# A change to a kernel

A Trainium2 kernel in raw Bass. Each change is traced through the code before it is run; then its result is given, and at the end why.

## The inputs

From the reference program:

~~~python
D_MODEL = 1024
BATCH = 1
SEQ = 512
DEPTH = 1
N_HEADS = 16
HEAD_DIM = 64
N_KV = 4
HPG = N_HEADS // N_KV
ATTN_DIM = N_HEADS * HEAD_DIM
KV_DIM = N_KV * HEAD_DIM
CMP_BLOCK = 32
CMP_STRIDE = 16
CMP_HIDDEN = 256
SEL_BLOCK = 64
N_SEL = 16
WINDOW = 512
Q_BLOCK = 128
FORCE_BONUS = 1e4
LRU_WIDTH = 1024
LRU_BLOCKS = 16
LRU_BW = LRU_WIDTH // LRU_BLOCKS
CONV_W = 4
LRU_C = 8.0
D_FF = -(-8 * D_MODEL // 768) * 256
IN_DIM = ATTN_DIM + 6 * KV_DIM + 3 * N_HEADS + 2 * LRU_WIDTH + 2 * D_MODEL
EPS = 1e-6
DEPTH_2 = 2
CHUNK = 64
QBLK = 128
POOL_WIDTH = D_MODEL
POOL_GROUPS = 4
POOL_GROUP = POOL_WIDTH // POOL_GROUPS
POOL_WINDOWS = (2, 4, 8, 16)
DIFF_QK_DIM = 128
DIFF_V_DIM = 2 * DIFF_QK_DIM
DIFF_HEADS = D_MODEL // DIFF_V_DIM
DIFF_QK_WIDTH = DIFF_HEADS * 2 * DIFF_QK_DIM
DIFF_V_WIDTH = DIFF_HEADS * DIFF_V_DIM
ROT_DIM = DIFF_QK_DIM // 4
ROPE_THETA = 500000.0
N_BRANCHES = 2
IN_WIDTH = POOL_WIDTH + 2 * DIFF_QK_WIDTH + DIFF_V_WIDTH + N_BRANCHES * D_MODEL
def setup_inputs(seed=0):
    out = dict(first_inputs(seed))
    for name, value in second_inputs(seed + 1).items():
        if name != "x":
            out[name + "_2"] = value
    return out
def setup_inputs(seed=0):
    import zlib
    import numpy as np
    out = dict(_drawn_inputs(seed))
    spreads = {}
    factors = {'norm1_g': 4.325,
     'q_norm_g': 8.0,
     'k_norm_g': 8.0,
     'cmp_pos_k': 8.0,
     'cmp_b1_k': 8.0,
     'cmp_b2_k': 21.795,
     'cmp_b1_v': 23.353,
     'cmp_b2_v': 8.0,
     'lru_ba': 8.0,
     'lru_bi': 8.0,
     'norm2_g': 3.099,
     'norm1_g_2': 2.991,
     'q_norm_g_2': 7.037,
     'k_norm_g_2': 6.734,
     'lam_k1_2': 3.096,
     'subln_g_2': 35.154,
     'pool_scale_2': 5.596,
     'norm2_g_2': 3.45}
    for name, (base, spread) in spreads.items():
        noise = np.random.default_rng([zlib.crc32(name.encode()), seed]).standard_normal(out[name].shape)
        drawn = base * np.exp(spread * noise) if base else spread * noise
        out[name] = __import__('jax').numpy.asarray(drawn.astype(out[name].dtype))
    for name, factor in factors.items():
        out[name] = (out[name] * factor).astype(out[name].dtype)
    return out
~~~

## The kernel

This version passes the check below. Parts that the changes do not touch are left out, as marked.

~~~python
from contextlib import ExitStack
import numpy as np
import concourse.bass as bass
from concourse import mybir
F32 = mybir.dt.float32
F32R = mybir.dt.float32r
ALU = mybir.AluOpType
ACT = mybir.ActivationFunctionType
AX = mybir.AxisListType
P = 128
T = 512
TT = T // P
D = 1024
KT = D // P
EPS = 1e-6
HEADS, HD, GROUPS = 16, 64, 4
# ... lines 17 to 19 left out
FT = DFF // P
# ... lines 21 to 34 left out
L_WO, L_GU, L_DN, C_LAYER = np.cumsum([52, 8, SEVEN * QUADS, 24]).tolist()
# ... lines 36 to 38 left out
U_WO, U_GU, U_DN, T_LAYER = np.cumsum([56, 8, 0, 8]).tolist()
def products_of(q):
    return (A11, S1, A12, S2, S4, A22, S3) if q == 0 else (A11, S1, S2, S4, A12, A22, S3)
def place_of(q, x):
# ... lines 43 to 49 stand in the diff
    units += [("g", 0, 0), ("g", 0, 1), ("p", HEADS2 - 1)]
    return units + [("g", m, x) for m in range(1, KT) for x in range(2)]
def query_chunk(n):
    return C_Q2 + n - 2 if n > 1 else (C_Q0, C_Q1)[n]
# ... lines 54 to 69 left out
CONST = {}
_at = 0
for _name, _n in (("ident", P), ("ones", P), ("blk", P), ("dist", T), ("cdist", TT * 32),
# ... lines 73 to 95 left out
def constants():
    c = np.zeros((P, CONST_N), np.float32)
    p = np.arange(P)[:, None]
    c[:, CONST["ident"]] = np.eye(P)
# ... lines 100 to 127 left out
        self.sem, self.names = sem, {x: i for i, x in enumerate(names)}
# ... lines 129 to 142 left out
def build(nc, a, out):
    with ExitStack() as ctx:
# ... lines 145 to 157 left out
        xT = keep(KT, T)
# ... lines 159 to 168 left out
        acc = keep(T)
# ... lines 170 to 278 left out
        yout = pl(TT, D)
# ... lines 280 to 294 left out
        psA = pb("psA", 2, T)
        psB = pb("psB", 5, T)
        psO = pb("psO", T)
        psS, psT = psB[:, 0:2, :], psB[:, 2:5, :]
# ... lines 299 to 313 left out
        ident, ones, blk = con[:, CONST["ident"]], con[:, CONST["ones"]], con[:, CONST["blk"]]
# ... lines 315 to 328 left out
        res_act = steps("residual_scalar", ["hi", "square"])
        res_dve = steps("residual_vector", ["lo", "sum"])
# ... lines 331 to 432 left out
        ou_act = steps("output_copied", ["all"])
# ... lines 434 to 466 left out
        def _(sp):
# ... lines 468 to 491 left out
            def rows(dst, r0, src, cols=slice(0, P)):
                n = src.shape[0]
                sp.dma_start(dst[r0:r0 + n, cols], src).then_inc(p_in, 16)
                done[0] += 1
            def vec(name, l=0):
                return a[name][l].rearrange("(r p) -> r p", p=P)
            for key, name in (("n1", "norm1_g"), ("n2", "norm2_g"), ("cb", "conv_b"), ("ba", "lru_ba"), ("bi", "lru_bi"),
                              ("lam", "lru_lambda"), ("b1k", "cmp_b1_k"), ("b1v", "cmp_b1_v")):
                rows(prow, PAR[key].start, vec(name))
            rows(prow, PAR["cw"].start, a["conv_w"][0].rearrange("k o (m p) -> (k o m) p", p=P))
            for half in range(2):
                cols = slice(half * HD, (half + 1) * HD)
                rows(prow, PAR["qg"].start, a["q_norm_g"], cols)
                rows(prow, PAR["kg"].start, a["k_norm_g"][0], cols)
                rows(prow, PAR["b2k"].start, a["cmp_b2_k"], cols)
            for key, name in (("posk", "cmp_pos_k"), ("posv", "cmp_pos_v")):
                rows(prow, PAR[key].start, a[name][0].rearrange("(j l) d -> j (l d)", l=2))
            for l in range(LAYERS):
                for key, name in (("n1", "norm1_g_2"), ("n2", "norm2_g_2"), ("ps", "pool_scale_2"), ("qg", "q_norm_g_2"),
                                  ("kg", "k_norm_g_2"), ("sub", "subln_g_2")):
                    rows(prow2, l * PAR2_N + PAR2[key].start, vec(name, l))
                for j, name in enumerate(("lam_q1_2", "lam_k1_2", "lam_q2_2", "lam_k2_2")):
                    rows(prow2, l * PAR2_N + PAR2["lam"].start + j, vec(name, l))
# ... lines 515 to 593 left out
            with sp.Fori(0, LAYERS) as l:
# ... lines 595 to 600 left out
                def head(x, n, j):
                    c = CHUNK2[x, n, j]
                    col = D * ("uqkv".index(x)) + n * V2
                    load(c0 + c, c % RAW, [(b, 0, wi2[:, bass.ds(l * KT + (4 * j + 2 * b), 2), col:col + V2]) for b in range(2)], head_rows, settle=True)
# ... lines 605 to 608 left out
                    c = CHUNK2["p", g]
                    load(c0 + c, c % RAW, [(2 * k, 2 * k + 2, pw2[:, bass.ds(l * 8 + (g * 2 + k), 1), :, :].squeeze(1)) for k in range(2)], settle=True)
                def query_key(n):
# ... lines 612 to 618 stand in the diff
                    head("v", 0, j)
                for n in range(HEADS2 - 1):
                    query_key(n + 1)
# ... lines 622 to 624 left out
                    for j in range(2):
                        head("v", n + 1, j)
# ... lines 627 to 635 left out
        def _(pool):
# ... lines 637 to 660 left out
            def query_lo(n, hd):
                rows = slice(hd * HD, (hd + 1) * HD)
# ... lines 663 to 668 left out
                pool.wait_ge(qi_act.sem, qi_act.at(n, f"head{hd}"))
                q = query_pair(n, hd)
                nc.gpsimd.tensor_tensor(q[rows, 1, :], h_t[rows, :], hi_f(q[rows, 0, :]), ALU.subtract).then_inc(ql_pool.sem, 1)
                pool.wait_ge(ql_pool.sem, ql_pool.at(n, f"lo{hd}"))
            def head_added(j):
# ... lines 674 to 676 left out
                pool.wait_ge(oa_pool.sem, oa_pool.at(j, "units"))
# ... lines 678 to 727 left out
            def quads(c, g, loads, stage, n):
# ... lines 729 to 739 left out
                def sum_high(q):
# ... lines 741 to 746 left out
                    if q == 0:
                        pool.wait_ge(res_dve.sem, res_dve.at(n + 7))
# ... lines 749 to 783 left out
        def tail_pe(pe, chunk, free, proj, norm, split_by, c0, t0, src, ready, k, n, g, x0, stage, f0):
            for w in range(8):
                proj(c0 + w, t0 + w, w, lambda h, kt: src[:, h, kt, :], None if w else ready, slot=slots_wo[w])
# ... lines 787 to 790 left out
            banks = {A11: psA[:, 0, :], S1: psT[:, 1, :], A12: psA[:, 0, :], S4: psT[:, 1, :], S2: psA[:, 1, :], A22: psT[:, 2, :], S3: psA[:, 1, :]}
# ... lines 792 to 804 left out
            for q in range(QUADS):
                for x in products_of(q):
                    if x == A11 and q:
                        pe.wait_ge(fs_dve.sem, fs_dve.at(g + (q - 1), "g1"))
                    elif x == A11:
                        pe.wait_ge(drained.sem, drained.at(t0 + 6))
                        pe.wait_ge(res_dve.sem, res_dve.at(n + 6, "lo"))
                    elif x == S1 and q:
                        pe.wait_ge(fs_dve.sem, fs_dve.at(g + (q - 1), "g2"))
                    elif x == S1:
                        pe.wait_ge(res_dve.sem, res_dve.at(n + 6))
                    elif x == S2 and q:
                        pe.wait_ge(fs_dve.sem, fs_dve.at(g + (q - 1), "h2"))
                    elif x == S2:
                        pe.wait_ge(res_dve.sem, res_dve.at(n + 7))
# ... lines 820 to 833 left out
            def down(i, m, first):
                free(t1 + i * 2 + m)
                for q in range(3):
                    s = 3 * m + q
                    rows = min(KT, FT - q * KT)
# ... lines 839 to 851 left out
        def attention_pe(pe, three, ahead, compress, hidden_transposes, second_layer, compressed_norm):
# ... lines 853 to 858 left out
                        pe.wait_ge(cm_dve.sem, cm_dve.at(n - 2, "add"))
# ... lines 860 to 864 left out
            def query_sums(n):
                pe.wait_ge(qs_act.sem, qs_act.at(n))
                mm(psA[:, n % 2, :], blk, h_sq[:, :], start=True, stop=True).then_inc(q_pe.sem, 1)
# ... lines 868 to 871 left out
            def scores(U, xs):
# ... lines 873 to 875 left out
                for x in xs:
# ... lines 877 to 882 left out
                    two(psS[:, x % 2, 0:w], lambda h: query_pair(n, hd)[:, h, qt * P:(qt + 1) * P], ks[:, br, n // 4, hd, 0:w]).then_inc(us_pe.sem, 1)
# ... lines 884 to 984 left out
        def _(pe):
# ... lines 986 to 1012 left out
            def norm(k, n):
                pe.wait_ge(res_dve.sem, res_dve.at(n))
                mm(psO[:, :], ones, acc[:, :], start=True, stop=True).then_inc(nm_pe.sem, 1)
            def headnorm(n, sums, w=T, squares=h_sq):
                pe.wait_ge(hn_act.sem, hn_act.at(n, "square"))
                mm(psO[:, 0:w], sums, squares, start=True, stop=True).then_inc(hn_pe.sem, 1)
# ... lines 1019 to 1051 left out
            for f in range(KT):
# ... lines 1053 to 1056 left out
                for t in range(TT):
                    i = nc.tensor.transpose(psA[:, f % 2, t * P:(t + 1) * P], xin[:, t, f * P:(f + 1) * P], ident)
                i.then_inc(su_pe.sem, 1)
            for s in range(4):
                proj(C_KV + s, T_KV + s, s, ready=None if s else lambda kt: pe.wait_ge(res_dve.sem, res_dve.at(kt)))
# ... lines 1062 to 1064 left out
            nc.tensor.transpose(psS[:, 1, 0:PAR_N], prow[0:PAR_N, :], con[0:PAR_N, 0:PAR_N]).then_inc(su_pe.sem, 1)
            nc.tensor.transpose(psS[:, 1, 256:256 + 2 * PAR2_N], prow2[0:2 * PAR2_N, :],
# ... lines 1067 to 1073 left out
            def gate_products():
                pe.wait_ge(cg_dve.sem, cg_dve.at(0, "gw_lo"))
                for kt in range(KT):
                    i = three(psS[0:48, 0, :], lambda h: gw[:, h, kt, :], lambda h: xg[:, h, kt, :], kt == 0, kt == KT - 1)
                i.then_inc(cg_pe.sem, 1)
            def v_transposes(n):
# ... lines 1080 to 1083 left out
                for t in range(TT):
                    i = nc.tensor.transpose(psT[:, n % 3, t * P:(t + 1) * P], kvraw[:, r, t * P:(t + 1) * P], ident)
# ... lines 1086 to 1123 left out
            def hidden_transposes(kv):
                pe.wait_ge(hr_dve.sem, hr_dve.at(kv))
                pe.wait_ge(cg_act.sem, cg_act.at(0))
                for m in range(2):
                    i = nc.tensor.transpose(hidden_bank(kv, m), hraw[:, kv, m * P:(m + 1) * P], ident)
# ... lines 1129 to 1152 left out
            def lru_products(m):
                pe.wait_ge(lf_dve.sem, lf_dve.at(m, "w1"))
                for w in range(2):
                    i = three(psS[:, w, :], lambda h: bd[:, h, w, :], lambda h: xcr[:, h, :], True, True)
# ... lines 1157 to 1175 left out
            with pe.Fori(0, LAYERS) as l:
                c0, t0 = l * C_LAYER + C_B2, l * T_LAYER + T_B2
                n0 = l * HEADS2
                def take(i):
                    if i < 2:
                        pe.wait_ge(drained.sem, drained.at(t0 + (i - 2)))
                    elif i >= 4:
                        pe.wait_ge(drained.sem, drained.at(t0 + (i - 4)))
# ... lines 1184 to 1186 left out
                def rows(x, n, j, kts=range(4), ready=None):
                    c, t = CHUNK2[x, n, j], TILE2[x, n]
                    if kts[0] == 0:
                        weights(c)
                        if j == 0:
                            take(t)
                            take(t + 1)
                    w = slots2[c % 3]
                    for k in kts:
                        kt = 4 * j + k
                        if ready is not None:
                            ready(kt)
                        for q in range(TT):
                            for m, (xh, wh) in enumerate(((0, 0), (0, 1), (1, 0))):
                                i = mm(ring(t + q // 2)[:, q % 2 * V2:(q % 2 + 1) * V2], xg[:, xh, kt, q * P:(q + 1) * P],
                                       w[:, wh, k * V2:(k + 1) * V2], start=kt == 0 and q % 2 == 0 and m == 0,
                                       stop=kt == KT - 1 and q % 2 == 1 and m == 2, skip_group_check=True)
                    if kts[-1] == 3:
                        i.then_inc(used.sem, 1)
# ... lines 1206 to 1225 left out
                def rows_transposes(n, x, b):
                    r = (n0 + n) * 4 + (2 * "qk".index(x) + b)
# ... lines 1228 to 1232 left out
                    for c in range(2):
                        for q in range(2):
                            i = nc.tensor.transpose(psO[:, (2 * c + q) * P:(2 * c + q + 1) * P], qn[:, b, (2 * q + c) * P:(2 * q + c + 1) * P], ident)
# ... lines 1236 to 1241 stand in the diff
                pe.wait_ge(ly_dve.sem, ly_dve.at(l, "products"))
                mm(psT[:, 0, 0:2], ones, small[:, 32:34], start=True, stop=True).then_inc(ly_pe.sem, 1)
# ... lines 1244 to 1250 stand in the diff
                columns(("u", 0), range(4))
                rows_transposes(0, "q", 1)
                columns(("u", 0), range(4, KT))
# ... lines 1254 to 1256 left out
                rows("v", 0, 0)
                rows_transposes(0, "k", 1)
                rows("v", 0, 1)
                for h in range(HEADS2 - 1):
                    n = n0 + h
                    scores2(n, 0, (0, 1))
                    rows("q", h + 1, 0, (0, 1))
                    scores2(n, 0, (2, 3))
                    rows("q", h + 1, 0, (2, 3))
                    scores2(n, 1, (0, 1))
                    rows("q", h + 1, 1, (0, 1))
                    scores2(n, 1, (2, 3))
                    rows("q", h + 1, 1, (2, 3))
                    rows("k", h + 1, 0)
                    rows("k", h + 1, 1, (0, 1))
                    rows_transposes(h + 1, "q", 0)
                    rows("k", h + 1, 1, (2, 3))
# ... lines 1274 to 1282 left out
                    rows("v", h + 1, 0)
                    sums2(n)
                    rows("v", h + 1, 1)
# ... lines 1286 to 1306 left out
                        columns(("g", m, x))
                tail_pe(pe, chunk, free, proj, norm, split_by, c0 + L_WO, t0 + U_WO, mix2, split_by(m2_dve, l * KT), l * 2 + 3, l * 16 + 24, l * QUADS + QUADS, l * 4 + 4, l + 1, l * (QUADS - 1) + (QUADS - 1))
            pe.wait_ge(drained.sem, drained.at(T_B2 + LAYERS * T_LAYER - 1))
            for t in range(TT):
                if t >= 2:
                    pe.wait_ge(ou_act.sem, ou_act.at(t - 2))
                for f in range(KT):
                    i = nc.tensor.transpose((psT, psS)[t % 2][:, f // 4, f % 4 * P:(f % 4 + 1) * P], xT[:, f, t * P:(t + 1) * P], ident)
                i.then_inc(ou_pe.sem, 1)
        @block.vector
        def _(dve):
            v = nc.vector
            count = [0]
            def link(i):
                i.then_inc(su_dve.sem, 1)
                count[0] += 1
                dve.wait_ge(su_dve.sem, count[0])
            def drain(c, t, s, dst):
                dve.wait_ge(used.sem, used.at(c))
                v.scalar_tensor_tensor(dst, psA[:, s % 2, :], -0.5, c_rs[:, :], ALU.mult, ALU.mult).then_inc(drained.sem, 1)
            def flat(b):
                return b[:, :, :, :].rearrange("p h k t -> p h (k t)")
            def residual(n, m, s, gain, add, c=None):
                x = xT[:, :, :].rearrange("p k t -> p (k t)")[:, bass.ds(m * T, T)]
                g2 = flat(xg)
                if add:
                    dve.wait_ge(used.sem, used.at(c))
                    v.tensor_tensor(x, x, psA[:, s, :], ALU.add).then_inc(drained.sem, 1)
                dve.wait_ge(res_act.sem, res_act.at(n, "hi"))
                v.scalar_tensor_tensor(g2[:, 1, bass.ds(m * T, T)], x, gain, hi_f(g2[:, 0, bass.ds(m * T, T)]),
                                       ALU.mult, ALU.subtract).then_inc(res_dve.sem, 1)
                if add is False and n:
                    dve.wait_ge(res_dve.sem, res_dve.at(n - 1))
                dve.wait_ge(res_act.sem, res_act.at(n, "square"))
                v.tensor_tensor(acc[:, :], acc[:, :], psT[:, 1 + s, :], ALU.add).then_inc(res_dve.sem, 1)
            def norm(k):
                dve.wait_ge(nm_act.sem, nm_act.at(k))
                v.scalar_tensor_tensor(n_b[:, :], psO[:, :], D * EPS, n_r2[:, :], ALU.add, ALU.mult).then_inc(nm_dve.sem, 1)
                dve.wait_ge(nm_dve.sem, nm_dve.at(k, "newton"))
                v.scalar_tensor_tensor(c_rs[:, :], n_b[:, :], 3.0, n_r0[:, :], ALU.subtract, ALU.mult).then_inc(nm_dve.sem, 1)
                v.memset(acc[:, :], 0.0).then_inc(nm_dve.sem, 1)
                dve.wait_ge(nm_dve.sem, nm_dve.at(k))
                settled(dve)
            def headnorm(n, src, gain, los, dim, w=T):
# ... lines 1351 to 1355 left out
                v.scalar_tensor_tensor(h_t[:, 0:w], src, gain, n_b[:, 0:w], ALU.mult, ALU.mult).then_inc(hn_dve.sem, 1)
                for part, rows, cols, dst, hi in los:
                    dve.wait_ge(hn_act.sem, hn_act.at(n, part))
                    v.tensor_tensor(dst, h_t[rows, cols], hi_f(hi), ALU.subtract).then_inc(hn_dve.sem, 1)
            def pcol(name, i=0):
                return par[:, PAR[name].start + i:PAR[name].start + i + 1]
            def setup_copy(f):
                dve.wait_ge(su_pe.sem, 2 + f)
                v.tensor_copy(xT[:, f, :], psA[:, f % 2, :]).then_inc(drained.sem, 1)
            v.memset(small[:, 60:61], EPS).then_inc(eps_in.sem, 1)
            link(v.memset(acc[:, :], 0.0))
# ... lines 1367 to 1371 left out
            for f in range(KT):
                if f + 1 < KT:
                    setup_copy(f + 1)
                residual(f, f, f % 2, pcol("n1", f), False)
# ... lines 1376 to 1392 left out
            def parameters():
                dve.wait_ge(su_pe.sem, KT + 3)
                link(v.tensor_copy(par[:, KT:], psS[:, 1, KT:PAR_N]))
                link(v.tensor_copy(par2[:, 0:2 * PAR2_N], psS[:, 1, 256:256 + 2 * PAR2_N]))
# ... lines 1397 to 1410 left out
            def gate_rows():
                dve.wait_ge(cg_pe.sem, cg_pe.at(0, "gates"))
                v.scalar_tensor_tensor(gsc[0:48, :], psS[0:48, 0, :], -0.5, c_rs[0:48, :], ALU.mult, ALU.mult).then_inc(cg_dve.sem, 1)
# ... lines 1414 to 1484 left out
            def query_newton(n):
                dve.wait_ge(qr_act.sem, qr_act.at(n))
                v.scalar_tensor_tensor(n_b[:, :], psA[:, n % 2, :], HD * EPS, n_r2[:, :], ALU.add, ALU.mult).then_inc(q_dve.sem, 1)
# ... lines 1488 to 1493 left out
            def maxima(U, xs):
                n, hd, o = U // 4, U % 4 // 2, 32 * (U % 2)
                dve.wait_ge(b_pool.sem, b_pool.at(n, f"head{hd}"))
                if U >= 2:
                    dve.wait_ge(ut_pe.sem, ut_pe.at(U - 2))
                for x in xs:
# ... lines 1500 to 1502 left out
                    v.tensor_tensor_reduce(out=Pm[:, U % 2, P_AT[qt]:P_AT[qt] + w], in0=bias[:, hd, T - w:T],
                                           in1=psS[:, x % 2, 0:w], scale=1.0, scalar=3e38, op0=ALU.add,
# ... lines 1505 to 1517 left out
            def scaled(U):
# ... lines 1519 to 1521 left out
                if U >= 2:
                    dve.wait_ge(oa_pool.sem, oa_pool.at(U // 2 - 1, "units" if U % 2 else "parts"))
# ... lines 1524 to 1536 left out
                dve.wait_ge(cm_dve.sem, cm_dve.at(n, "add"))
# ... lines 1538 to 1549 left out
            def c_lo(n):
                dve.wait_ge(ch_act2.sem, ch_act2.at(n))
                v.tensor_tensor(PTc[1][0:HD, :], psA[0:HD, (n + 1) % 2, :], hi_f(PTc[0][0:HD, :]), ALU.subtract).then_inc(cl_dve.sem, 1)
# ... lines 1553 to 1661 left out
            def lru_lo(m):
# ... lines 1663 to 1665 left out
                for b in range(2):
                    rows = slice(b * HD, (b + 1) * HD)
                    dve.wait_ge(lf_act.sem, lf_act.at(m, f"w{b}"))
                    v.tensor_tensor(bd[rows, 1, :, rows], lruw[rows, :, m, :], hi_f(bd[rows, 0, :, rows]), ALU.subtract).then_inc(lf_dve.sem, 1)
# ... lines 1670 to 1728 left out
            link(v.memset(acc[:, :], 0.0))
# ... lines 1730 to 1747 left out
            def tail_dve(c0, t0, k, n, of, gain1):
# ... lines 1749 to 1751 left out
                def added(m):
                    dve.wait_ge(used.sem, used.at(c0 + m))
                    v.tensor_tensor(xT[:, m, :], xT[:, m, :], psA[:, m % 2, :], ALU.add).then_inc(drained.sem, 1)
                def squares_added(m):
                    dve.wait_ge(res_act.sem, res_act.at(n + m, "square"))
                    v.tensor_tensor(acc[:, :], acc[:, :], psT[:, 1 + m % 2, :], ALU.add).then_inc(res_dve.sem, 1)
                def even_operands(j):
                    dve.wait_ge(res_act.sem, res_act.at(n + 2 * j, "hi"))
# ... lines 1760 to 1762 left out
                    v.tensor_tensor(xe[:, 1, 0:2, j, :], even2[:, 0:T].rearrange("p (u t) -> p u t", u=2), hi_f(xe[:, 0, 0:2, j, :]), ALU.subtract).then_inc(res_dve.sem, 1)
                def odd_operands(j):
                    dve.wait_ge(res_act.sem, res_act.at(n + 2 * j + 1, "hi"))
# ... lines 1766 to 1772 left out
                def odd_lo(j):
                    dve.wait_ge(xo_act.sem, xo_act.at(x0 + j))
                    dve.wait_ge(xo_dve.sem, xo_dve.at(x0 + j, "t3"))
                    v.tensor_tensor(other[:, 1, :, j, :], odd_high.rearrange("p (u t) -> p u t", u=4), hi_f(other[:, 0, :, j, :]), ALU.subtract).then_inc(res_dve.sem, 1)
# ... lines 1777 to 1783 left out
                def lo(q, x):
# ... lines 1785 to 1789 left out
                    if q or x in (S2, S4, S3):
                        dve.wait_ge(wc_act.sem, wc_act.at(p0 + (5 * q - 2 + {A11: 0, S1: 1, S2: 2, S4: 3, S3: 4}[x])))
                        dve.wait_ge(w_lo.sem, w_lo.at(c1 + (at - 1)))
                        src = psS[:, :, :].rearrange("p b t -> p (b t)")
# ... lines 1794 to 1806 left out
                def middle_sum(q):
                    dve.wait_ge(used.sem, used.at(c1 + place_of(q, S2)))
                    dve.wait_ge(fs_act.sem, fs_act.at(g + q, "first"))
                    step(v.tensor_tensor(n_b[:, :], psA[:, 1, :], first_product, ALU.add))
# ... lines 1811 to 1818 left out
                def gate_low(q):
                    dve.wait_ge(used.sem, used.at(c1 + place_of(q, A12)))
                    step(v.scalar_tensor_tensor(halves(gate2, 0), pairs(psA[:, 0, :]), -0.5, scale(0), ALU.mult, ALU.mult))
                def up(q):
                    dve.wait_ge(used.sem, used.at(c1 + place_of(q, S3)))
                    step(v.tensor_tensor(n_r0[:, :], psA[:, 1, :], first_product, ALU.add))
# ... lines 1825 to 1827 left out
                    step(v.tensor_tensor(psA[:, 1, :], psA[:, 1, :], fifth_product, ALU.add))
                def product_high(q):
                    dve.wait_ge(fs_act.sem, fs_act.at(g + q, "silu"))
                    own(q, "c22")
                    step(v.tensor_tensor(halves(hid_raw[:, 2 * q:2 * q + 2, :], 1), pairs(psA[:, 1, :]), halves(gate2, 1), ALU.mult))
# ... lines 1833 to 1837 left out
                    v.tensor_tensor(hid[:, 0, at, :], hid_raw[:, at, :], hi_f(hid[:, 1, 2 * i:2 * i + 2, :]), ALU.subtract).then_inc(fl_dve.sem, 1)
                def down_residual(m):
                    s = m % 2
                    dve.wait_ge(used.sem, used.at(c2 + (3 * m + 2)))
                    v.scalar_tensor_tensor(psA[:, s, :], psA[:, s, :], -0.5, c_rs[:, :], ALU.mult, ALU.mult).then_inc(dn_dve.sem, 1)
                    dve.wait_ge(dn_dve.sem, dn_dve.at(d0 + m))
                    v.tensor_tensor(xT[:, m, :], xT[:, m, :], psA[:, s, :], ALU.add).then_inc(drained.sem, 1)
                    residual(n + 8 + m, m, s, gain1(m), None)
                g, x0, d0, f0, p0 = of(QUADS), of(KT // 2), of(KT), of(QUADS - 1), of(5 * QUADS - 2)
                c2 = c1 + SEVEN * QUADS
                out_ahead = {0: [2], 1: [3, 4], 2: [5], 3: [6], 4: [7]}
                for j in range(KT // 2):
                    added(2 * j)
                    for w in out_ahead.get(2 * j, []):
                        out_lo(w)
# ... lines 1853 to 1917 left out
            def token_scale(l):
# ... lines 1919 to 1927 left out
                step(v.tensor_scalar(ctok[:, 12:16], ctok[:, 0:4], 0.25 / QK2, None, ALU.mult), "rows")
# ... lines 1929 to 1941 left out
            def row_sums(n, x, b):
                dve.wait_ge(qk_act.sem, qk_act.at(n * 4 + (2 * "qk".index(x) + b)))
                v.tensor_reduce(rows2[:, b, 0:4], sq[:, b, :].rearrange("p (j d) -> p j d", d=QK2), AX.X, ALU.add).then_inc(qs_dve.sem, 1)
            def rows_apply(n, h, x, b):
                r, t = n * 4 + (2 * "qk".index(x) + b), TILE2[x, h]
# ... lines 1947 to 1963 left out
                for f in range(2):
                    by = tab[:, f, 2 * b:2 * b + 2, "qk".index(x), :].unsqueeze(2).broadcast_to([P, 2, 2, ROT])
# ... lines 1966 to 1970 left out
            def rows_lo(n, x, b):
                j = "qk".index(x)
# ... lines 1973 to 1984 left out
            def maxima2(n, c, xs):
                o = 32 * c
                for x in xs:
# ... lines 1988 to 1991 left out
                    v.tensor_tensor_reduce(out=Pm2[:, c, P_AT[qt]:P_AT[qt] + w], in0=con2[:, CON2["chunk"]][:, T - w:T],
                                           in1=psS[:, x % 2, 0:w], scale=1.0, scalar=-3.3e38, op0=ALU.add, op1=ALU.max,
# ... lines 1994 to 2032 left out
            with dve.Fori(0, LAYERS) as l:
                c0, t0 = l * C_LAYER + C_B2, l * T_LAYER + T_B2
# ... lines 2035 to 2037 left out
                dve.wait_ge(res_dve.sem, res_dve.at(l * 16 + 23))
# ... lines 2039 to 2054 left out
                def pool2(m):
                    g = m // 2
                    w, e = POOL_W[g], CONST["edge"].start + sum(POOL_W[:g])
                    dve.wait_ge(drained.sem, drained.at(t0 + TILE2["u", m]))
# ... lines 2059 to 2204 left out
                def gain(name):
                    start = PAR2_N if name == "next" else PAR2[name].start
                    return lambda m: lay[:, bass.ds(m + start, 1)]
                tail_dve(c0 + L_WO, t0 + U_WO, l * 2 + 3, l * 16 + 24, lambda each: l * each + each, gain("next"))
        @block.scalar
        def _(act):
# ... lines 2211 to 2217 left out
            def roots(sums, dim, of, n, w=T):
                ac(n_r2[:, 0:w], sums, ACT.Ln, bias=small[:, 60:61], scale=1.0 / dim).then_inc(of.sem, 1)
                act.wait_ge(of.sem, of.at(n, "log"))
                ac(n_r0[:, 0:w], n_r2[:, 0:w], ACT.Exp, scale=-0.5).then_inc(of.sem, 1)
                act.wait_ge(of.sem, of.at(n, "root"))
                ac(n_r2[:, 0:w], n_r0[:, 0:w], ACT.Square, scale=dim ** -0.5).then_inc(of.sem, 1)
            def residual(n, t, m, s, gain):
                x = xT[:, :, :].rearrange("p k t -> p (k t)")[:, bass.ds(m * T, T)]
                act.wait_ge(drained.sem, drained.at(t))
                ac(flat(xg)[:, 0, bass.ds(m * T, T)], x, ACT.Copy, scale=gain).then_inc(res_act.sem, 1)
                ac(psT[:, 1 + s, :], x, ACT.Square).then_inc(res_act.sem, 1)
            def norm(k, load=True):
                if load:
                    logexp()
                act.wait_ge(nm_pe.sem, nm_pe.at(k))
                roots(psO[:, :], D, nm_act, k)
            def headsquare(src, dst=h_sq):
                ac(dst, src, ACT.Square).then_inc(hn_act.sem, 1)
            def headroots(n, his, dim, w=T):
# ... lines 2237 to 2239 left out
                for half, dst in enumerate(his):
                    ac(dst, h_t[half * HD:(half + 1) * HD, 0:w], ACT.Copy).then_inc(hn_act.sem, 1)
# ... lines 2242 to 2244 left out
            for f in range(KT):
                residual(f, f, f, f % 2, pcol("n1", f))
            norm(0)
            def blocks(n):
# ... lines 2249 to 2253 left out
                ac(Et[:, 0], kvraw[:, n, :], ACT.Copy).then_inc(e_act.sem, 1)
                act.wait_ge(e_dve.sem, e_dve.at(n, "lo"))
                for odd in range(2):
                    ac(E1[kv][odd * HD:(odd + 1) * HD, :, bass.ds(2 * x * T // 2, T // 2)], hi_f(Et[0:HD, :, odd::2]), ACT.Copy).then_inc(e_act.sem, 1)
            def small_highs():
                act.wait_ge(g_in, G_DMAS * 16)
                ac(gw[:, 0], gwraw[:, :, :], ACT.Copy).then_inc(cg_hi.sem, 1)
                ac(w2[:, :, 0], w2raw[:, :, :, :], ACT.Copy).then_inc(cg_hi.sem, 1)
# ... lines 2262 to 2265 left out
            def weight_hi0(c):
# ... lines 2267 to 2272 left out
                ac(half(c % SPLIT)[:, 0], wraw[:, c % RAW], ACT.Copy).then_inc(w_hi.sem, 1)
# ... lines 2274 to 2280 left out
            def value_hi(n):
                br, x = n // 2, n % 2
                act.wait_ge(vt_pe.sem, vt_pe.at(n))
                ac(vtok[:, br, :, x, :, 0, :], psT[:, n % 3, :].rearrange("p (k g d) -> p k g d", g=2, d=HD), ACT.Copy).then_inc(vt_act.sem, 1)
# ... lines 2285 to 2287 left out
            def hidden(n):
# ... lines 2289 to 2294 left out
                ac(hidr[:, kv, 0, m], hidc[:, m, :], ACT.Copy).then_inc(ch_act.sem, 1)
            def query_square(n):
                act.wait_ge(drained.sem, drained.at(query_tile(n)))
                ac(h_sq[:, :], raw_query(n)[:, :], ACT.Square).then_inc(qs_act.sem, 1)
            def query_roots(n):
# ... lines 2300 to 2302 left out
                roots(psA[:, n % 2, :], HD, qr_act, n)
            def query_hi(n, hd):
# ... lines 2305 to 2308 left out
                rows = slice(hd * HD, (hd + 1) * HD)
                ac(query_pair(n, hd)[rows, 0, :], h_t[rows, :], ACT.Copy).then_inc(qi_act.sem, 1)
# ... lines 2311 to 2319 left out
            def hi(U):
# ... lines 2321 to 2323 left out
                ac(PT[:, 0, :], psT[:, :, :].rearrange("p b t -> p (b t)")[:, 0:1280], ACT.Copy).then_inc(uh_act.sem, 1)
# ... lines 2325 to 2328 left out
            def c_hi(n):
                act.wait_ge(ct_pe.sem, ct_pe.at(n))
                ac(PTc[0][0:HD, :], psA[0:HD, (n + 1) % 2, :], ACT.Copy).then_inc(ch_act2.sem, 1)
            def out_hi(n):
                act.wait_ge(ot_pe.sem, ot_pe.at(n))
                ac(attnT[:, 0, n, :], psO[:, :], ACT.Copy).then_inc(oh_act.sem, 1)
# ... lines 2335 to 2387 left out
            def weight_hi1(c):
# ... lines 2389 to 2393 left out
                ac(slots1[c % 3][:, 0], wraw[:, c % RAW], ACT.Copy).then_inc(w_hi.sem, 1)
# ... lines 2395 to 2429 left out
            def lru_inputs(m):
# ... lines 2431 to 2435 left out
                for b in range(2):
                    rows = slice(b * HD, (b + 1) * HD)
# ... lines 2438 to 2446 left out
            def lru_rates(m):
                act.wait_ge(lr_pe.sem, lr_pe.at(m))
                lru_step(ac(psO[:, :], psS[:, 0, :], ACT.Sigmoid, bias=pcol("ba", m)))
                lru_step(ac(i_[:, :], psS[:, 1, :], ACT.Sigmoid, bias=pcol("bi", m)))
# ... lines 2451 to 2454 left out
                lru_step(ac(psT[:, 0, :], a_[:, :], ACT.Square))
# ... lines 2456 to 2458 left out
            def lru_output_hi(m):
                act.wait_ge(lb_dve.sem, lb_dve.at(m, "out"))
                lru_step(ac(lruT[:, 0, m, :], u_[:, :], ACT.Copy))
# ... lines 2462 to 2490 left out
            for m in range(KT):
# ... lines 2492 to 2494 left out
                ac(attnT[:, 0, m, :], xc[:, :], ACT.Copy).then_inc(mh_act.sem, 1)
# ... lines 2496 to 2499 left out
            def tail_act(c0, r0, t0, k, n, g, x0, loads, gain2, gain1):
# ... lines 2501 to 2503 left out
                def even_operands(j):
                    m = 2 * j
                    act.wait_ge(drained.sem, drained.at(t0 + m))
                    if j:
                        act.wait_ge(xo_dve.sem, xo_dve.at(x0 + j - 1))
                    ac(even2[:, 0:T + half_t].rearrange("p (u t) -> p u t", t=half_t)[:, 0:3:2, :], xT[:, m, :].rearrange("p (u t) -> p u t", u=2),
                       ACT.Copy, scale=gain2(m)).then_inc(res_act.sem, 1)
                    ac(psT[:, 1, :], xT[:, m, :], ACT.Square).then_inc(res_act.sem, 1)
                    act.wait_ge(xo_dve.sem, xo_dve.at(x0 + j, "t1"))
                    ac(xe[:, 0, 0:2, j, :], even2[:, 0:T].rearrange("p (u t) -> p u t", u=2), ACT.Copy).then_inc(xo_act.sem, 1)
                def odd_operands(j):
                    m = 2 * j + 1
                    act.wait_ge(drained.sem, drained.at(t0 + m))
                    if j:
                        act.wait_ge(res_dve.sem, res_dve.at(n + m - 2))
                    ac(odd_low, xT[:, m, 0:half_t], ACT.Copy, scale=gain2(m)).then_inc(xo_act.sem, 1)
                    ac(odd_high[:, 0:half_t], xT[:, m, half_t:T], ACT.Copy, scale=gain2(m)).then_inc(res_act.sem, 1)
                    act.wait_ge(xo_act.sem, xo_act.at(x0 + j, "low"))
                    ac(xe[:, 0, 2, j, :], odd_low, ACT.Copy).then_inc(xo_act.sem, 1)
                    ac(psT[:, 2, :], xT[:, m, :], ACT.Square).then_inc(res_act.sem, 1)
                    act.wait_ge(xo_dve.sem, xo_dve.at(x0 + j, "t3"))
                    ac(other[:, 0, :, j, :], odd_high.rearrange("p (u t) -> p u t", u=4), ACT.Copy).then_inc(xo_act.sem, 1)
                def out_hi(w):
                    act.wait_ge(wload[w % RAW], (r0 + w // RAW) * 32 + 32)
                    act.wait_ge(used.sem, used.at(c0 + (w - (2 if w < 4 else 3))))
                    ac(slots_wo[w][:, 0], wraw[:, w % RAW], ACT.Copy).then_inc(w_hi.sem, 1)
                def down_hi(d):
                    act.wait_ge(wload[d % RAW], (r0 + (2 + d // RAW)) * 32 + 32)
                    act.wait_ge(used.sem, used.at(c2 + (d - 3)))
                    ac(slots2[d % 3][:, 0], wraw[:, d % RAW], ACT.Copy).then_inc(w_hi.sem, 1)
                def hi(c):
# ... lines 2535 to 2545 left out
                    ac(quad_slot(c)[:, 0], src[:, :], ACT.Copy).then_inc(w_hi.sem, 1)
# ... lines 2547 to 2552 left out
                    ac(psS[:, :, :].rearrange("p b t -> p (b t)"), src[:, :], ACT.Copy).then_inc(wc_act.sem, 1)
                def first(q):
# ... lines 2555 to 2557 left out
                    ac(first_product, psA[:, 0, :], ACT.Copy).then_inc(fs_act.sem, 1)
                def fifth(q):
# ... lines 2560 to 2562 left out
                    ac(fifth_product, psT[:, 1, :], ACT.Copy).then_inc(fs_act.sem, 1)
# ... lines 2564 to 2566 left out
                def hidden_hi(i):
# ... lines 2568 to 2572 left out
                    ac(hid[:, 1, 2 * i:2 * i + 2, :], hid_raw[:, 2 * i:2 * i + 2, :], ACT.Copy).then_inc(fh_act.sem, 1)
# ... lines 2574 to 2616 left out
                    hidden_hi(i)
                for m in range(KT):
                    if m < KT - 1:
                        down_hi(3 * m + 3)
                        down_hi(3 * m + 4)
                        down_hi(3 * m + 5)
                    residual(n + 8 + m, t0 + 8 + m, m, m % 2, gain1(m))
            tail_act(C_WO, R_WO // RAW, T_WO, 1, 8, 0, 0, lambda q: (q // 2 + 1) * 64, lambda m: col("n2", m), lambda m: par2[:, bass.ds(m + PAR2["n1"].start, 1)])
            def weight_hi(c0, r0, c):
                if c == 3:
                    act.wait_ge(w_hi.sem, w_hi.at(c0 + 2))
                act.wait_ge(wload[c % RAW], (r0 + c // RAW) * 32 + 32)
                act.wait_ge(used.sem, used.at(c0 + (c - 3)))
                w = slots2[c % 3] if c < L_WO else slots_wo[c - L_WO]
                ac(w[:, 0], wraw[:, c % RAW], ACT.Copy).then_inc(w_hi.sem, 1)
            def squares2(c0, n, h, x):
                act.wait_ge(used.sem, used.at(c0 + CHUNK2[x, h, 1]))
                for b in range(2):
                    for q in range(2):
                        at = slice(q * V2, (q + 1) * V2)
                        ac(sq[:, b, at], ring(TILE2[x, h] + b)[:, at], ACT.Square, scale=ctok[:, 2 * b + q:2 * b + q + 1]).then_inc(qk_act.sem, 1)
            def roots2(n, x, b):
                k = n * 4 + (2 * "qk".index(x) + b)
# ... lines 2640 to 2643 left out
            def hi2(n, x, b):
                j = "qk".index(x)
                act.wait_ge(qt_pe.sem, qt_pe.at(n * 4 + (2 * j + b)))
                ac(qk2[:, 2 * j:2 * j + 2, 0, b * V2:(b + 1) * V2], psO[:, :].rearrange("p (c d) -> p c d", d=V2),
                   ACT.Copy, scale=lay[:, PAR2[x + "g"]]).then_inc(qh_act.sem, 1)
            def values2(c0, n, h):
                act.wait_ge(used.sem, used.at(c0 + CHUNK2["v", h, 1]))
                for q in range(TT):
                    ac(vtok2[:, 0, q, :], ring(TILE2["v", h] + q // 2)[:, q % 2 * V2:(q % 2 + 1) * V2], ACT.Copy,
# ... lines 2653 to 2660 left out
            def split2(n):
                act.wait_ge(a2_pe.sem, a2_pe.at(n, "t"))
                ac(PT2[:, 0, :], pT2(), ACT.Copy).then_inc(a2_act.sem, 1)
            def outsquares2(n):
                act.wait_ge(a2_pe.sem, a2_pe.at(n, "v"))
                for d in range(2):
                    ac(os2[:, d, :], psS[:, d, :], ACT.Copy).then_inc(a2_act.sem, 1)
                    ac(Pm2[:, 1, d * T:(d + 1) * T], psS[:, d, :], ACT.Square).then_inc(a2_act.sem, 1)
# ... lines 2669 to 2671 left out
            with act.Fori(0, LAYERS) as l:
                t0 = l * T_LAYER + T_B2
# ... lines 2674 to 2678 left out
                def pooled(m):
                    act.wait_ge(up_dve.sem, up_dve.at(l, f"mean{m}"))
                    ac(mix2[:, 0, m], n_b[:, :], ACT.Copy).then_inc(up_act.sem, 1)
# ... lines 2682 to 2744 left out
                def sigmoid(m, x):
                    act.wait_ge(drained.sem, drained.at(t0 + TILE2["g", m, x]))
                    ac(mg2[:, x, :], mg2[:, x, :], ACT.Sigmoid).then_inc(m2_act.sem, 1)
                def merged(m):
                    act.wait_ge(m2_dve.sem, m2_dve.at(l * KT + m, "sum"))
                    ac(mix2[:, 0, m, :], mt2[:, :], ACT.Copy).then_inc(m2_act.sem, 1)
# ... lines 2751 to 2773 left out
                    merged(m)
                tail_act(c0 + L_WO, r0 + L_WO // RAW, t0 + U_WO, l * 2 + 3, l * 16 + 24, l * QUADS + QUADS, l * 4 + 4,
                         lambda q: l * ((QUADS + 1 - q % 2) // 2 * 64) + ((QUADS + 1 - q % 2) // 2 + q // 2 + 1) * 64, lambda m: lay[:, bass.ds(m + PAR2["n2"].start, 1)],
                         lambda m: lay[:, bass.ds(m + PAR2_N, 1)])
            for t in range(TT):
                act.wait_ge(ou_pe.sem, ou_pe.at(t))
                ac(yout[:, t, :], (psT, psS)[t % 2][:, 0:2, :].rearrange("p b d -> p (b d)"), ACT.Copy).then_inc(ou_act.sem, 1)
                act.wait_ge(ou_act.sem, ou_act.at(t))
                act.dma_start(out[0, t * P:(t + 1) * P, :], yout[:, t, :]).then_inc(stored, 16)
            act.wait_ge(stored, TT * 16)
def kernel(**inputs):
    import concourse.bacc as bacc
    from concourse.bass_utils import run_bass_kernel_spmd
# ... lines 2787 to 2794 left out
~~~

## The check

Each version is built for the chip and then run in the instruction-level simulator with its race detector on. The run must end, and the outputs must be finite and agree with the reference within bounds. A version can fail by a data race, a semaphore race, a deadlock, NaN or inf, wrong values, a read of memory that it has not written, or a refusal by the build. The simulator fills memory that was never written with NaN and refuses most reads of bytes that still belong to an earlier tile.

## Change 1, to the kernel above

~~~diff
--- before.py
+++ after.py
@@ -43,7 +43,7 @@
     return SEVEN * q + products_of(q).index(x)
 def mixer_order():
     head = [("q", 0), ("q", 1), ("k", 0), ("k", 1)]
-    units = [(x, 0, j) for x, j in head] + [("u", 0), ("u", 1), ("v", 0, 0), ("v", 0, 1)]
+    units = [("q", 0, 0), ("k", 0, 0), ("q", 0, 1), ("k", 0, 1)] + [("u", 0), ("u", 1), ("v", 0, 0), ("v", 0, 1)]
     for n in range(HEADS2 - 1):
         units += [(x, n + 1, j) for x, j in head]
         units += [("u", 2 * n + 2), ("p", n), ("u", 2 * n + 3), ("v", n + 1, 0), ("v", n + 1, 1)]
@@ -612,7 +612,9 @@
                     for x in "qk":
                         for j in range(2):
                             head(x, n, j)
-                query_key(0)
+                for j in range(2):
+                    for x in "qk":
+                        head(x, 0, j)
                 for m in range(2):
                     columns(("u", m), m * P)
                 for j in range(2):
@@ -1236,6 +1238,7 @@
                     i.then_inc(qt_pe.sem, 1)
                 ready = split_by(res_dve, l * 16 + 16)
                 rows("q", 0, 0, ready=ready)
+                rows("k", 0, 0)
                 rows("q", 0, 1, ready=ready)
                 pe.wait_ge(res_dve.sem, res_dve.at(l * 16 + 23))
                 mm(psO[:, :], ones, acc[:, :], start=True, stop=True)
@@ -1244,7 +1247,6 @@
                 for t in range(TT):
                     i = mm(psT[:, 0, 8 + t:9 + t], acc[:, t * P:(t + 1) * P], ones[:, 0:1], start=True, stop=True)
                 i.then_inc(nm_pe.sem, 1)
-                rows("k", 0, 0)
                 rows("k", 0, 1, (0, 1))
                 rows_transposes(0, "q", 0)
                 rows("k", 0, 1, (2, 3))
~~~

### Trace

1. The hunks.
- Hunk 1, `mixer_order`: head 0's units go from q00, q01, k00, k01 to q00, k00, q01, k01. This presumably feeds `CHUNK2` and `TILE2`, hence `wraw` slots (`c % RAW`), `slots2[c % 3]`, the counts of `used` and `wload`, and ring banks.
- Hunk 2, SP: the loads for head 0 follow the new order.
- Hunks 3 and 4, PE: `rows("k", 0, 0)` moves up between the two q halves, ahead of the norm matmuls into `psO` and `psT[:, 0]`. It touches `ring(TILE2["k",0])`, `ring(TILE2["k",0]+1)`, `xg`, `slots2` and `used`.

2. Chunk numbers. With `CHUNK2` taken as the place in the unit list, the old values are q00=0, q01=1, k00=2, k01=3. The new values are q00=0, k00=1, q01=2, k01=3. SP's loop gives j=0: q, k and j=1: q, k, so c = 0, 1, 2, 3 in order. PE calls q00, k00, q01, k01, so `used` increments once per `kts[-1] == 3` in chunk order 0, 1, 2, 3. Slots are 0, 1, 2, 0. SP and PE agree on the numbering, and later chunks keep their numbers.

3. Readers of `used` by name. `squares2` waits on `used.at(c0 + CHUNK2[x, h, 1])`. For q this is now chunk 2, which is q01, so it still waits for the complete sum. For k it is chunk 3, unchanged. `weight_hi` for c=3 waits on `used.at(c0 + 0)` before overwriting slot 0, and q00 is still chunk 0. For c=4 it waits on chunk 1 for slot 1, now k00, which is the reader of that slot.

4. `xg` with no `ready`. The moved call reads `xg[:, xh, kt]` for kt = 0..3. The preceding `rows("q", 0, 0, ready=ready)` has already waited on PE for kt 0..3, so both halves are written before k00 issues. k01 reads kt 4..7 after q01's waits. No new unwritten read arises.

5. Tile numbers. The construction of `TILE2` is left out. If tiles are assigned at j=0 or at first appearance, q gets 0,1 and k gets 2,3 in both orders. In `take`, `i < 2` waits on `drained.at(t0 + i - 2)`, and i = 2, 3 wait on nothing. This fits q at 0,1 and k at 2,3, so k00 takes its two banks with no wait of its own.

6. Which banks are ring(2) and ring(3), and who last used them? `ring` is left out. The `i - 4` in `take` gives a ring of four banks. Just after the norm, the code writes `psT[:, 0, 0:2]` and `psT[:, 0, 8 + t]` while q's sums sit in ring(0) and ring(1), and `psO`, `psS` serve transposes and scores. The four remaining banks are `psA[:, 0]`, `psA[:, 1]`, `psT[:, 1]` and `psT[:, 2]`. The waits on `drained.at(t0-2)` and `drained.at(t0-1)` match `down_residual` freeing `psA[:, s]` for m = 6, 7. So q sits in `psA`, and k by elimination in `psT[:, 1]` and `psT[:, 2]`.

7. Those banks hold the residual squares. ACT's `residual` writes `ac(psT[:, 1 + s, :], x, ACT.Square)` after `drained.at(t0 + 8 + m)`. DVE reads it in `tensor_tensor(acc, acc, psT[:, 1 + s, :], ALU.add)`, the "sum" step. For m = 6 this is `psT[:, 1]` with n = l*16+22, and for m = 7 it is `psT[:, 2]` with n = l*16+23. At l=0, `tail_act` is called with n=8, so n+8+7 = 23, which agrees with the constant.

8. Was k00 ordered after those accesses? In the old order it came after `pe.wait_ge(res_dve.sem, res_dve.at(l * 16 + 23))`, the last sum, which closed the hazard. Now PE's waits before k00 are as follows.
- `drained.at(t0-1)`: the m=7 add into `xT`. ACT's Square for m=7 only starts after this same event.
- `ready(kt)` for kt ≤ 3: `res_dve` steps of residuals 16..22 only.
- `weights(1)`: left out. Its `w_hi` increment comes from `weight_hi` on ACT, which in program order lies after `tail_act`, so it may well follow the Square for m=7. The DVE low-half split for chunk 1 may likewise come after the m=7 sum in DVE's program, in the next layer's code.

9. The weights wait is therefore the deciding question. Some low halves are produced by DVE (`lo`, `w_lo`), and the ScalarE/VectorE queues are strict FIFO according to the Trainium skill, "PSUM — Partial Sum Buffer". If chunks 0..2 were split only in the layer loop of ScalarE and VectorE, then `weights(0)` would already imply every residual, and the per-kt `ready` on q00 and q01 would be pointless. `weight_hi` also has the special case `c == 3` waiting on `w_hi.at(c0 + 2)`. That case indicates chunks 0..2 are split elsewhere and earlier, consistent with `down_hi` looking three chunks ahead and stopping at `m < KT - 1`, with a prefetch during the tail. In that reading `weights(1)` passes before residual 7 finishes and orders nothing on `psT[:, 1:3]`.

10. Weighing. Numbering, slots and `xg` close. The k banks lose their only printed guard. PE's first k00 matmuls (kt=0, q=2 with `start`) write `psT[:, 2]`, unordered against ACT's Square for m=7 and DVE's read of it. The bank mapping is inferred by elimination and `weights` is unseen, which leaves some room for a pass. Wrong norm sums would follow only after the race detector has fired, so the forecast is a PSUM data race at layer 0.

Verdict before the run: it fails with a data race (chance of passing: 17 in 100).

### Result

The version failed with a data race.

~~~text
PsumBankConflict: PSUM bank conflict (core 0): PE WRITE(psB) and the earlier Activation WRITE(psB) both use PSUM bank 6, partitions 0-31, and nothing orders them: the earlier instruction is Activation instruction #748 and engine PE is only synchronized with Activation instructions through #746.
Prior Instruction I-23121 : ACT Activation out=[dt.float32@psB_set+2048:[[2560, 128], [1, 512]]] in=[dt.float32@b1_49_set+3584:[[4096, 128], [1, 512]], 0, 1, 0] func=ActivationFunctionType.Square  update:S[residual_scalar]++1
Current Instruction I-9932 :  PE Matmult out=[dt.float32@psB_set+2048:[[2560, 128], [1, 256]]] in=[dt.float32r@b3_51_set:[[4096, 128], [1, 256]], dt.float32r@b4_52_set+256:[[8192, 128], [1, 128]]] start_tensor_calc=True stop_tensor_calc=False tile_size=(128, 128) tile_position=(0, 0) 
~~~

## Trying a fix

Steps 8 and 10 found this: bank 6 at `psB_set+2048` is `psT[:, 2]`, and Activation #748 reading offset 3584 is the m=7 Square, with PE ordered only through #746. PE must see `res_dve.at(l * 16 + 23)` before k00; moving the existing wait keeps the new chunk order.

~~~diff
--- before.py
+++ after.py
@@ -1239,7 +1239,7 @@
                 ready = split_by(res_dve, l * 16 + 16)
                 rows("q", 0, 0, ready=ready)
+                pe.wait_ge(res_dve.sem, res_dve.at(l * 16 + 23))
                 rows("k", 0, 0)
                 rows("q", 0, 1, ready=ready)
-                pe.wait_ge(res_dve.sem, res_dve.at(l * 16 + 23))
                 mm(psO[:, :], ones, acc[:, :], start=True, stop=True)
                 pe.wait_ge(ly_dve.sem, ly_dve.at(l, "products"))
~~~

The last sum follows ACT's Square for m=7 and is DVE's last read of `psT[:, 2]`, so k00 then owns both k banks. That sum needs no product of this layer, so the earlier wait should not deadlock. The remaining risk is chunk 2: q01 now needs it before the norm matmuls, and if its halves are likely split only after the norm, a deadlock would show. The special case `c == 3` suggests an earlier split. Chance of passing: 77 in 100.

The patched version passed the check.

The run confirms that no race, deadlock or wrong value remains, chunk 2 included (not run on a chip). The patch cures the fault, but "PE must see `res_dve.at(l * 16 + 23)` before k00" is too wide: k00's q = 0 and q = 1 write `psT[:, 1]`, which `drained.at(t0-1)` covers. In the loop of `rows` only the six products of kt = 0, q = 0 and q = 1 come before the first write to `psT[:, 2]`, so the wait is early by those six products alone. The rest of k00, and q01 behind it in PE's order, cannot start before the m = 7 sum while k00 stands ahead of q01 and the m = 7 Square is in `psT[:, 2]`. The split of chunk 2 was a guess at left-out lines.

## Why change 1 failed

The rule, from the message and the Trainium skill's "PSUM — Partial Sum Buffer": two engines on one bank × quadrant need a semaphore between them. Before the change, all of k's products followed `pe.wait_ge(res_dve.sem, res_dve.at(l * 16 + 23))`. A chip could be harmed, depending on timing: overlap raises a collision error, and a late Square overwrites k's partial sums.

The trace in hindsight. Steps 6 to 8 decided it: k in `psT[:, 1:3]`, the m = 7 Square in `psT[:, 2]`, the wait at `l * 16 + 23` now behind.

Step 10 is false in "The k banks lose their only printed guard": only `psT[:, 2]` does. `psT[:, 1]` stays covered by `drained.at(t0-1)`, since VectorE's m = 7 add follows its wait on the m = 6 Square and its sum.

Steps 2, 5, 6 and 9 rested on left-out `CHUNK2`, `TILE2`, `ring` and `weights`. The message confirms the bank and that `weights(1)` does not order the Square; it does not name the layer. The pass of the patched version agrees with step 2 on the chunk order. Step 8 is also false, provided the left-out `weights(1)` waits for chunk 1's `w_hi`, where it places that increment after `tail_act` in ACT's program: PE would then have been synchronized with Activation past #748, and the message says #746. Step 9's reading, an earlier split, fits the message.

To carry over. When a matmul group moves ahead of a wait on PE, list every other engine's last write and read of each PSUM bank it targets, including scratch use under another name. Check per bank which remaining wait reaches those accesses.
